# A change to a kernel

A Trainium2 kernel in raw Bass. Each change is traced through the code before it is run; then its result is given, and at the end why.

## The inputs

From the reference program:

~~~python
D_MODEL = 1024
BATCH = 1
SEQ = 512
DEPTH = 1
HEAD_DIM = 64
A_Q_HEADS = 8
A_KV_HEADS = 2
A_GROUP = A_Q_HEADS // A_KV_HEADS
B_GROUPS = ((128, 1), (512, 4), (2048, 16))
B_HEADS_PER_GROUP = 4
B_HEADS = B_HEADS_PER_GROUP * len(B_GROUPS)
GRID_W = 64
ROPE_THETA = 10000.0
Q_BLOCK = 128
N_EXPERTS = 16
EXPERT_FF = 1024
EC_CAPACITY_FACTOR = 2
NORM_EPS = 1e-6
NEG_INF = -1e30
A_Q_W = A_Q_HEADS * HEAD_DIM
A_KV_W = A_KV_HEADS * HEAD_DIM
B_W = B_HEADS * HEAD_DIM
B_OUT_W = B_HEADS_PER_GROUP * HEAD_DIM
N_IN = A_Q_W + 2 * A_KV_W + 3 * B_W + 2 * D_MODEL
kernel_name = "hybrid_gqa2drope_dilated_alibi_ecmoe"
_drawn_inputs = setup_inputs
def setup_inputs(seed: int = 0) -> dict:
    key = jax.random.key(seed)
    ks = jax.random.split(key, 16)
    f32 = jnp.float32
    nrm = lambda k, shape, fan_in: jax.random.normal(k, shape, f32) * (fan_in ** -0.5)
    gain = lambda k, shape: 1.0 + 0.02 * jax.random.normal(k, shape, f32)
    return {
        "x": jax.random.normal(ks[0], (BATCH, SEQ, D_MODEL), f32),
        "norm1_g": gain(ks[1], (DEPTH, D_MODEL)),
        "w_in": nrm(ks[2], (DEPTH, D_MODEL, N_IN), D_MODEL),
        "b_gates": 0.1 * jax.random.normal(ks[3], (DEPTH, 2 * D_MODEL), f32),
        "q_norm_g": gain(ks[4], (DEPTH, HEAD_DIM)),
        "k_norm_g": gain(ks[5], (DEPTH, HEAD_DIM)),
        "w_o_a": nrm(ks[6], (DEPTH, A_Q_W, D_MODEL), A_Q_W),
        "w_o_b": nrm(ks[7], (DEPTH, B_OUT_W, D_MODEL), B_OUT_W),
        "w_out": nrm(ks[8], (DEPTH, D_MODEL, D_MODEL), D_MODEL),
        "norm2_g": gain(ks[9], (DEPTH, D_MODEL)),
        "w_router": nrm(ks[10], (DEPTH, D_MODEL, N_EXPERTS), D_MODEL),
        "w_gate": nrm(ks[11], (DEPTH, N_EXPERTS, D_MODEL, EXPERT_FF), D_MODEL),
        "w_up": nrm(ks[12], (DEPTH, N_EXPERTS, D_MODEL, EXPERT_FF), D_MODEL),
        "w_down": nrm(ks[13], (DEPTH, N_EXPERTS, EXPERT_FF, D_MODEL), EXPERT_FF),
        "normf_g": gain(ks[14], (D_MODEL,)),
    }
def setup_inputs(seed=0):
    import zlib
    import numpy as np
    out = dict(_drawn_inputs(seed))
    spreads = {}
    factors = {'norm1_g': 7.175,
     'b_gates': 7.675,
     'q_norm_g': 8.0,
     'k_norm_g': 8.0,
     'norm2_g': 3.278,
     'normf_g': 2.876}
    for name, (base, spread) in spreads.items():
        noise = np.random.default_rng([zlib.crc32(name.encode()), seed]).standard_normal(out[name].shape)
        drawn = base * np.exp(spread * noise) if base else spread * noise
        out[name] = __import__('jax').numpy.asarray(drawn.astype(out[name].dtype))
    for name, factor in factors.items():
        out[name] = (out[name] * factor).astype(out[name].dtype)
    return out
~~~

## The kernel

This version passes the check below. Parts that the changes do not touch are left out, as marked.

~~~python
import math
from contextlib import ExitStack
import numpy as np
import concourse.bass as bass
from concourse import mybir
ALU = mybir.AluOpType
ACT = mybir.ActivationFunctionType
F32 = mybir.dt.float32
F32R = mybir.dt.float32r
I32 = mybir.dt.int32
AX = mybir.AxisListType.X
P = 128
SEQ = 512
D = 1024
NT = SEQ // P
KC = D // P
# ... lines 17 to 25 left out
CAP = 2 * SEQ // NE
EPS = 1e-6
# ... lines 28 to 46 left out
SCALE = HD ** -0.5
SLOPES = [2.0 ** (-8.0 * (i + 1) / B_HEADS) for i in range(B_HEADS)]
# ... lines 49 to 56 left out
def encoder_block(nc, x, norm1_g, w_in, b_gates, q_norm_g, k_norm_g, w_o_a, w_o_b, w_out, norm2_g,
# ... lines 58 to 80 left out
    ident = sb("ident", [P], 104)
# ... lines 82 to 109 left out
    x2 = sb("x2", [NT, D], 80)
    out_hi = sb("out_hi", [HALF_OUT, KC, P], W0, F32R)
    out_lo = sb("out_lo", [HALF_OUT, KC, P], W0 + 16, F32R)
    squares2 = sb("squares2", [D], 105.5)
    h2T = sb("h2T", [2, KC, P], 96)
# ... lines 115 to 135 left out
    HALF = KC // 2
    PART = HALF // 2
# ... lines 138 to 149 left out
    xinT = sb("xinT", [KC, 2 * CAP], 96)
    pick = sb("pick", [NT, 2, CAP], 100, F32R)
    act = sb("act", [2, SEQ], 105.5)
    xin_next = sb("xin_next", [SEQ], 102)
# ... lines 154 to 171 left out
    g2_rows = small[:, 192:200]
    bg = small[:, 16:32]
    ssq, rstd = small[:, 32:36], small[:, 36:40]
    neg_half = small[:, 40:80]
# ... lines 176 to 178 left out
    ssq_half = small[:, 184:192]
    gq, gk = sb("gq", [HD], W0 + 70), sb("gk", [HD], W0 + 70.25)
    with ExitStack() as ctx:
        def sem(name):
            return ctx.enter_context(nc.semaphore(name))
        psum = ctx.enter_context(nc.psum_tensor("psum", [P, 8, 512], F32))
        bank = [psum[:, i, :] for i in range(8)]
# ... lines 186 to 191 left out
        tp = bank[4:8]
# ... lines 193 to 245 left out
        sumsq2 = sem("sumsq2")
        rstd2 = sem("rstd2")
        xn_hi_done = sem("xn_hi_done")
        xn_lo_done = sem("xn_lo_done")
        x2_turned = sem("x2_turned")
        h2T_act_done = sem("h2T_act_done")
        h2T_dve_done = sem("h2T_dve_done")
# ... lines 253 to 272 left out
        gathered = sem("gathered")
        xin_read = sem("xin_read")
        xin_turned = sem("xin_turned")
        xin_done = sem("xin_done")
# ... lines 277 to 303 left out
        groups += [("res", p, c) for p in (0, 1) for c in range(NT)] + [("res", 2, NT - 1)]
        g_at = {g: n for n, g in enumerate(groups)}
        bank_of = [n % 4 for n, g in enumerate(groups) if g[0] == "tok"]
        bank_of += [3, 5, 3, 5, 3, 5, 3] + [6, 0, 1, 2, 3] + [6, 6] + [i % 4 for i in range(2 * KC - 2)]
        bank_of += [i % 4 for i in range(NT)] + [i % 2 for i in range(NT + 1)]
        logit_bank = (2, 3, 2, 3)
        by_act = [g[0] in ("tok", "gate") for g in groups]
        NA = A_HEADS * NT
        RES0 = g_at[("res", 0, 0)]
        N_COL = 2 * NG * 2
        N_TOK = 4 * NT
        def raw_home(n):
# ... lines 316 to 355 left out
        LAST_DOWN = N_PARTS - 8
# ... lines 357 to 362 left out
        def wait_part_used(eng, m):
            eng.wait_ge(w_slot_used[place_of(m)], PART * turn_of(m) + (1 if m >= LAST_DOWN else PART))
        def wait_place_free(eng, m):
            if turn_of(m):
                eng.wait_ge(w_slot_used[place_of(m)], PART * turn_of(m))
        def wait_row_free(eng, m, row):
            eng.wait_ge(w_slot_used[place_of(m)], PART * (turn_of(m) - 1) + row + 1)
# ... lines 370 to 380 left out
        Q_BANKS, K_BANK = (0, 1, 3, 0), 2
# ... lines 382 to 384 left out
        def halves_of(hh):
            return slice(HD * hh, HD * hh + HD), slice(HD - HD * hh, 2 * HD - HD * hh)
        def turned_q(c, hh):
            return tp[Q_BANKS[c]][halves_of(hh)[0], :].rearrange("p (h i) -> p h i", i=P)
# ... lines 389 to 398 left out
        def wait_row_sum(eng, f):
            eng.wait_ge(scattered, 8 * (PAIRS - 1) + f + 1)
# ... lines 401 to 408 stand in the diff
        def pieces_done(c, n=None):
            return sum(pieces(i) for i in range(c)) + (pieces(c) if n is None else n)
# ... lines 411 to 434 left out
        def _(sp):
# ... lines 436 to 463 left out
            def load_part(m):
# ... lines 465 to 467 left out
                half, piece = divmod(m, 2)
                if m >= LAST_DOWN:
                    half, piece = LAST_DOWN // 2 + 2 * (m % 2), (m - LAST_DOWN) // 2
                if m >= LAST_DOWN + 4:
                    f, piece = divmod(m - LAST_DOWN - 4, 2)
# ... lines 473 to 487 left out
                sp.dma_start(wslot[place][:, :, :].rearrange("p k n -> p (k n)"),
                             rows_of(half)[:, n * piece:n * piece + n]).then_inc(w_slot_in[place], 16)
            def load_rows(m):
                half, piece = divmod(m, 2)
# ... lines 492 to 506 left out
            for n in range(len(strips)):
# ... lines 508 to 515 left out
                if strips[n] == ("out", D // P - 1):
                    sp.wait_ge(branch_done, 2 * KC)
                    for c in range(NT):
                        sp.dma_start(x2[:, c, :], x_t[:, c, :]).then_inc(x_tile_in[c], 16)
# ... lines 520 to 535 left out
            sp.wait_ge(sumsq2, 2)
            sp.wait_ge(x2_turned, 2)
# ... lines 538 to 542 left out
            sp.wait_ge(sumsq2, NT + 1)
            sp.wait_ge(x2_turned, NT + 1)
# ... lines 545 to 555 left out
            sp.dma_start(out_rows, x2[:, :, :].rearrange("p c d -> p (c d)")).then_inc(out_written, 16)
# ... lines 557 to 559 left out
        def _(pool):
            pool.memset(neg_half, -0.5).then_inc(neg_half_set, 1)
# ... lines 562 to 564 left out
            def settle(ins):
                ins.then_inc(pool_step, 1)
                steps[0] += 1
                pool.wait_ge(pool_step, steps[0])
            def power(sums, into, n, width, done):
                settle(pool.tensor_scalar(into, sums, 1.0 / width, EPS, ALU.mult, ALU.add))
                pool.tensor_tensor(into, into, neg_half[:, 0:n], ALU.pow).then_inc(done, 1)
            def power_of_sum(c):
                pool.wait_ge(ssq3, c + 1)
                settle(pool.tensor_scalar(rstd[:, c:c + 1], ssq[:, c:c + 1], 1.0, EPS, ALU.mult, ALU.add))
                pool.tensor_tensor(rstd[:, c:c + 1], rstd[:, c:c + 1], neg_half[:, 0:1], ALU.pow).then_inc(rstd3, 1)
            def rstd_of_x(c):
                pool.wait_ge(sumsq_done, c + 1)
                power(ssq[:, c:c + 1], rstd[:, c:c + 1], 1, D, rstd_done)
            for c in range(NT):
                rstd_of_x(c)
            w = A_HEADS + A_KV
            for c in range(NT):
                pool.wait_ge(a_sumsq, c + 1)
# ... lines 584 to 593 stand in the diff
            pool.memset(same_row[:, :, :, 0], 0.0).then_inc(masks_set, 1)
            pool.memset(same_row[:, :, :, 1:NT], 1.0).then_inc(masks_set, 1)
            pool.iota(row_steps[:, :], [[1, NT]], base=0, channel_multiplier=NT).then_inc(masks_set, 1)
            pool.wait_ge(aff_done, NT)
            for n, (c, h) in enumerate(LOW_BY_POOL):
                pool.wait_ge(xn_hi_done, c + 1)
                cols = slice(SEQ * h, SEQ * h + SEQ)
                pool.tensor_tensor(xn_lo[:, c, cols].rearrange("p (k i) -> p k i", k=HALF),
                                   x2[:, c, cols].rearrange("p (i k) -> p k i", k=HALF),
# ... lines 603 to 611 left out
            pool.tensor_tensor(ssq_half[:, 2:3], ssq_half[:, 2:3], neg_half[:, 0:1], ALU.pow).then_inc(rstd3, 1)
# ... lines 613 to 617 left out
        def _(act_):
            act_.dma_start(g1_row[0:1, :], norm1_g).then_inc(g1_in, 16)
            act_.dma_start(ident[:, :], identity).then_inc(ident_in, 16)
            def square_x(c):
# ... lines 622 to 624 left out
                act_.activation(squares[:, :], x_in[:, c, :], ACT.Square,
                                accum_out=ssq[:, c:c + 1]).then_inc(sumsq_done, 1)
            def high_hT(c):
                width = KC // pieces(c)
# ... lines 629 to 633 left out
            def split_hi(n):
# ... lines 635 to 641 left out
                raw, hi, _ = parts_of(n)
                act_.activation(hi, raw, ACT.Copy).then_inc(w_hi_done, 1)
# ... lines 644 to 650 left out
            for dst, src in ((gq, q_norm_g), (gk, k_norm_g)):
                act_.dma_start(dst[:, :], src[0].partition_broadcast(P)).then_inc(rope_parts_in, 16)
# ... lines 653 to 659 left out
            def read_tok(kind, p, c):
                n = g_at[("tok", kind, p, c)]
                src = bank[bank_of[n]][:, 0:P * (2 if (kind, p) in (("a", 0), ("v", 4)) else 4)]
                act_.wait_ge(proj_done, n + 1)
                if kind == "v":
                    width = src.shape[1]
                    act_.activation(vB[:, c, P * p:P * p + width], src, ACT.Copy).then_inc(proj_read_act, 1)
                elif p == 0:
                    act_.activation(zA[:, c, 0:4, :], src.rearrange("p (h d) -> p h d", d=HD),
                                    ACT.Copy).then_inc(proj_read_act, 1)
                else:
                    act_.activation(zA[:, c, 4:10, :], src[:, 0:3 * P].rearrange("p (h d) -> p h d", d=HD), ACT.Copy)
                    act_.activation(vA[:, c, :], src[:, 3 * P:4 * P], ACT.Copy).then_inc(proj_read_act, 1)
            def high_q(c):
                act_.wait_ge(a_turned, c + 1)
                for hh in range(2):
                    act_.activation(qA[halves_of(hh)[0], hh:A_HEADS:2, P * c:P * c + P], turned_q(c, hh), ACT.Copy,
                                    scale=SCALE).then_inc(a_hi_done, 1)
            def high_k(kv):
                act_.wait_ge(a_turned, NT)
                half, other = halves_of(kv)
                for v, rows in enumerate((half, other)):
                    act_.activation(kA[rows, kv, v, :], tp[K_BANK][half, :], ACT.Copy).then_inc(a_hi_done, 1)
# ... lines 683 to 710 left out
            def soft_exp(u, width, src):
                act_.wait_ge(nmax_done, u + 1)
                wait_probs_free(act_, u)
                act_.activation(probs_of(u)[:, 0:width], src, ACT.Exp, bias=column(nmax, u),
                                scale=1.0 if u < NA else -1.0,
                                accum_out=column(rsum, u)).then_inc(exp_done, 1)
# ... lines 717 to 728 left out
            def read_o(i):
                act_.wait_ge(pv_done, i + 1)
                act_.activation(oT_hi[:, i, :], tp[2][:, :], ACT.Copy).then_inc(o_hi_done, 1)
            def high_col(g, hh):
                _, kind, grp, hp = col_groups[g]
                act_.wait_ge(proj_done, N_TOK + g + 1)
                src = bank[bank_of[N_TOK + g]]
                half = slice(HD * hh, HD * hh + HD)
                other = slice(HD - HD * hh, 2 * HD - HD * hh)
                if kind == "q":
                    last = act_.activation(q_of(hp, hh, grp)[half, :], src[half, :], ACT.Copy,
                                           scale=SCALE / SLOPES[2 * hp + hh])
# ... lines 741 to 800 left out
            for j in range(KC):
# ... lines 802 to 814 left out
                    split_hi(at[("wo", j)] + RING)
                act_.wait_ge(merged, j + 1)
                act_.activation(mT[:, :, 0, j, :], m_a[:, :].rearrange("p (c i) -> p c i", i=P), ACT.Copy)\
# ... lines 818 to 834 stand in the diff
                    act_.wait_ge(logits_done, c - 1)
# ... lines 836 to 841 stand in the diff
                                accum_out=ssum[:, c:c + 1]).then_inc(sexp_done, 1)
            def high_xn(c):
                tile_summed(act_, c)
                act_.activation(xn_hi[:, c, :].rearrange("p (h k i) -> p h k i", h=2, k=HALF),
                                x2[:, c, :].rearrange("p (h i k) -> p h k i", h=2, k=HALF), ACT.Copy)\
                    .then_inc(xn_hi_done, 1)
            def read_four_parts():
                act_.wait_ge(four_parts_done, 1)
                act_.activation(four_parts[:, :, :].rearrange("p c i -> p (c i)"), bank[logit_bank[1]][:, P:3 * P],
                                ACT.Copy).then_inc(four_parts_read, 1)
            def read_two(c):
# ... lines 853 to 861 stand in the diff
            act_.activation(aff_parts[:, :, :, 2, 0], rstd[:, :].unsqueeze(2).to_broadcast([P, NT, PAIRS]), ACT.Copy)\
                .then_inc(aff_hi_done, 1)
            def high_sum(c):
                act_.wait_ge(added, 8 * (PAIRS - 2) + 2 * c + 2)
                act_.activation(sum_hi[:, c, :], x2[:, c, :], ACT.Copy).then_inc(sum_hi_done, 1)
            def square_tile_sum(c):
                act_.wait_ge(scattered, 8 * (PAIRS - 1))
                if c:
# ... lines 870 to 881 stand in the diff
                wait_part_used(act_, part_at(i // 2, w_gate, 1, i % 2, HALF - 1))
                if i >= 2:
                    act_.wait_ge(act_turned, i - 1)
                act_.wait_ge(slot_aff_done, 4 * (i // 2 + 1))
                act_.activation(act[:, i % 2, :], bank[2 * (i % 2)][:, :], ACT.Sigmoid,
                                scale=slot_vals[:, i // 2 % 2, i % 2, 2:3]).then_inc(sig_done, 1)
            def read_act(i):
                act_.wait_ge(act_turned, i + 1)
                act_.activation(actT[:, i % 2, :, :],
                                bank[2 * (i % 2)][:, :].rearrange("p (k i) -> p k i", i=P),
                                ACT.Copy).then_inc(actT_done, 1)
            def high_y(p, e):
# ... lines 894 to 896 left out
                for f in range(2):
                    act_.activation(y_hi[CAP * e:CAP * e + CAP, SEQ * f:SEQ * f + SEQ],
                                    bank[4 + e][CAP * f:CAP * f + CAP, :], ACT.Copy).then_inc(y_hi_done, 1)
            def square_rows(f):
                wait_row_sum(act_, f)
                act_.activation(junk[:, f, :], row_sum(f), ACT.Square, scale=D ** -0.5,
                                accum_out=ssq_half[:, f:f + 1]).then_inc(ssq3, 1)
# ... lines 904 to 915 stand in the diff
                    for f in range(2):
                        act_.wait_ge(gf_spread, f + 1)
                        act_.activation(gf[:, SEQ * f:SEQ * f + SEQ], bank[2 + f][:, :], ACT.Copy).then_inc(gf_done, 1)
# ... lines 919 to 941 left out
            act_.activation(rows[:, 0:SEQ], rows[:, 0:SEQ], ACT.Copy, scale=ssq_half[:, 2:3]).then_inc(fin_act_done, 1)
        @block.tensor
        def _(pe):
# ... lines 945 to 952 left out
            def turn_x(c):
                width = KC // pieces(c)
# ... lines 955 to 969 left out
            def res_steps(p, c, k0, k1, parts_done=None):
                n, (first, width) = g_at[("res", p, c)], res_part(p, c)
                if k0 == 0:
                    wait_split(pe, at[("out", first + width - 1)])
# ... lines 974 to 983 left out
            def tok_group(kind, i, c, k0=0, k1=KC):
                n, cols, parts = g_at[("tok", kind, i, c)], slice(P * c, P * c + P), tok_parts(kind, i)
                width = parts[0].shape[1]
                if k0 == 0:
                    wait_split(pe, at[(kind, i + width - 1)])
# ... lines 989 to 1018 left out
            def first_group(c):
                s = at[("a", 0)]
                n, cols = g_at[("tok", "a", 0, c)], slice(P * c, P * c + P)
                into = bank[bank_of[n]][:, 0:2 * P]
# ... lines 1023 to 1183 left out
            for j in range(KC):
# ... lines 1185 to 1193 left out
                for b, (k0, k1) in enumerate(((0, OA), (OA, OA + OB))):
                    for k in range(k0, k1):
                        mm = split_product(tp[2 * (j % 2) + b][:, :], k - k0, k1 - k0,
# ... lines 1197 to 1199 left out
            def turn_x2(c, p=None, k0=0, k1=KC):
                tile_summed(pe, c, p)
                if c >= 2 and k0 == 0:
                    pe.wait_ge(h2T_act_done, c - 1)
                    pe.wait_ge(h2T_dve_done, c - 1)
                for k in range(k0, k1):
                    t = pe.transpose(tp[2 * (c % 2) + k // HALF][:, P * (k % HALF):P * (k % HALF) + P],
# ... lines 1207 to 1213 stand in the diff
                for k in range(k0, k1):
                    mm = pe.matmul(bank[logit_bank[c]][:, 0:NE], h2T[:, c % 2, k, :], w_rt[:, k, :],
                                   start=(k == 0), stop=(k == KC - 1))
                if k1 == KC:
                    mm.then_inc(logits_done, 1)
            def route_two():
                pe.wait_ge(h2T_act_done, 2)
                pe.wait_ge(h2T_dve_done, 2)
                pe.wait_ge(w_rt_gap_set, 1)
                for k in range(KC):
                    j = k % 4
                    mm = pe.matmul(bank[logit_bank[1]][32 * j:32 * j + 32, P:3 * P], w_rt_wide[:, k, :],
                                   h2T[:, 0:2, k, :], start=(k < 4), stop=(k >= 4))
# ... lines 1227 to 1253 left out
            route(2)
            turn_x2(3, 1, 0, KC - 2)
            res_steps(2, 3, 0, KC)
# ... lines 1257 to 1263 stand in the diff
            keep_clock(4)
            pe.wait_ge(aff_done, NT)
            turn_aff(1).then_inc(route_turned, 1)
# ... lines 1267 to 1271 left out
            pe.transpose(bank[2][:, 0:NE], joined[0:NE, CAP - 1:CAP].to_broadcast([NE, P]), ident[0:NE, 0:NE])\
# ... lines 1273 to 1281 left out
            def gather_slots(p, into):
# ... lines 1283 to 1287 left out
                for c in range(NT):
                    mm = pe.matmul(into[:, 0:6], pick[:, c, :, :], aff_parts[:, c, p, :, :],
                                   start=(c == 0), stop=(c == NT - 1))
                mm.then_inc(slots_gathered, 1)
            def gather_first(c, n):
                cols = slice(2 * P * n, 2 * P * n + 2 * P)
                for part in (xn_hi, xn_lo):
                    mm = pe.matmul(bank[6 + n][:, 0:2 * P], pick[:, c, :, :], part[:, c, cols],
# ... lines 1296 to 1312 stand in the diff
                    for part in (xn_hi, xn_lo):
                        mm = pe.matmul(bank[6 + f][:, :], pick[:, c, :, :], part[:, c, cols],
                                       start=(c == 0 and part is xn_hi), stop=(c == NT - 1 and part is xn_lo))
                mm.then_inc(gathered, 1)
            def turn_xin(p, f):
                pe.wait_ge(xin_read, xin_count(p, f))
                for k in range(HALF):
                    t = pe.transpose(bank[6 + f][:, P * k:P * k + P], xin_of[f][:, P * k:P * k + P], ident[:, :])
                t.then_inc(xin_turned, 1)
            def turn_pick(p, into):
                for c in range(NT):
                    t = pe.transpose(into[:, P * c:P * c + P],
                                     pick[:, c, :, :].rearrange("p a s -> p (a s)").bitcast(F32),
                                     ident[:, :])
                t.then_inc(give_turned, 1)
            def gate_up(p, e, h, between):
                if p or h:
                    pe.wait_ge(xin_done, xin_count(p, h))
# ... lines 1331 to 1339 left out
                if p == e == h == 0:
                    steps.sort(key=lambda step: step[1] // PART)
                for step, (n, k) in enumerate(steps):
# ... lines 1343 to 1350 stand in the diff
                                       wslot[place_of(m)][:, k % PART, SEQ * f:SEQ * f + SEQ],
                                       start=(h == 0 and k == 0), stop=(h == 1 and k == HALF - 1))
                    mm.then_inc(w_slot_used[place_of(m)], 1)
                    between(2 * HALF * h + step)
            def turn_act(i):
                pe.wait_ge(act_done, i + 1)
                for k in range(NT):
                    part = act[:, i % 2, :].rearrange("p (i k) -> p k i", k=NT)[:, k, :]
                    t = pe.transpose(bank[2 * (i % 2)][:, P * k:P * k + P], part, ident[:, :])
# ... lines 1360 to 1382 left out
            def scatter(p, tiles):
                pe.wait_ge(give_done, p + 1)
                pe.wait_ge(y_lo_done, 4 * p + 4)
                for c in tiles:
                    for f in range(2):
                        if c >= 2:
                            pe.wait_ge(added, 8 * p + 2 * (c - 2) + f + 1)
                        elif c and p + 1 < PAIRS:
                            pe.wait_ge(xin_done, xin_count(p + 1, f))
# ... lines 1392 to 1400 left out
                gather_first(c, 0)
            for c in range(NT - 1):
# ... lines 1403 to 1412 stand in the diff
                    if step == 5 and p > 1:
                        scatter(p - 1, (0, 1))
# ... lines 1415 to 1425 left out
            def pair_rows(into):
                pe.wait_ge(pick_done, NT + PAIRS - 1)
                for c in range(NT):
                    pe.matmul(into[:, 0:P], pick[:, c, :, :], pick[:, c, :, :], start=(c == 0), stop=(c == NT - 1),
# ... lines 1430 to 1519 left out
        def _(dve):
            steps = [0]
            def settle(ins):
                ins.then_inc(dve_step, 1)
                steps[0] += 1
                dve.wait_ge(dve_step, steps[0])
            dve.memset(ones[:, :], 1.0).then_inc(ones_set, 1)
            def norm_x(c):
                dve.wait_ge(rstd_done, c + 1)
                width = D // pieces(c)
                for n in range(pieces(c)):
# ... lines 1531 to 1533 left out
                    dve.scalar_tensor_tensor(x_in[:, c, cols], x_in[:, c, cols], rstd[:, c:c + 1], g1_wide[:, cols],
                                             ALU.mult, ALU.mult).then_inc(x_normed, 1)
# ... lines 1536 to 1557 left out
            for n, g in enumerate((gq, gk)):
# ... lines 1559 to 1561 left out
                for b in range(2):
                    dst = rope_t[:, n, 1, :, :].rearrange("p c (a b i) -> p c a b i", a=2, b=2)[:, :, :, b, :]
                    src = rope_in[:, 1, :, :].rearrange("p c (a b i) -> p c a b i", a=2, b=2)[:, :, :, b, :]
# ... lines 1565 to 1568 left out
            def low_q(c):
                for hh in range(2):
# ... lines 1571 to 1573 left out
                    dve.scalar_tensor_tensor(q[other, :, cols], turned_q(c, hh), SCALE, q[half, :, cols].bitcast(F32),
                                             ALU.mult, ALU.subtract).then_inc(a_lo_done, 1)
            def low_k(kv):
                dve.wait_ge(a_hi_done, a_read("k", kv))
                half, other = halves_of(kv)
                src, high = tp[K_BANK][half, :], kA[half, kv, 0, :].bitcast(F32)
                dve.tensor_tensor(kA[half, kv, 1, :], src, high, ALU.subtract).then_inc(a_lo_done, 1)
                dve.tensor_tensor(kA[other, kv, 0, :], src, high, ALU.subtract).then_inc(a_lo_done, 1)
# ... lines 1582 to 1584 left out
            for c in range(NT):
# ... lines 1586 to 1591 left out
                dve.tensor_reduce(ssqA[:, NH * c:NH * c + NH], t1[:, :, :], AX, ALU.add).then_inc(a_sumsq, 1)
            dve.wait_ge(a_sumsq, NT)
            for c in range(NT):
# ... lines 1595 to 1613 left out
                dve.tensor_tensor(rotated[:, c % 2, :, :], t1[:, :, :], t2[:, :, :], ALU.add).then_inc(a_rotated, 1)
# ... lines 1615 to 1621 left out
            def norm_probs(u, width):
# ... lines 1623 to 1625 left out
                dve.tensor_scalar(p, p, column(rinv, u), None, ALU.mult).then_inc(probs_normed, 1)
# ... lines 1627 to 1630 left out
            def low_col(g, hh):
                _, kind, grp, hp = col_groups[g]
                dve.wait_ge(col_hi_done, 2 * g + hh + 1)
                src = bank[bank_of[N_TOK + g]]
# ... lines 1635 to 1699 left out
            for j in range(KC):
# ... lines 1701 to 1718 left out
                dve.tensor_tensor(m_a[:, :], m_a[:, :], m_b[:, :], ALU.add).then_inc(merged, 1)
# ... lines 1720 to 1726 left out
            def add_residual(p, c):
# ... lines 1728 to 1731 left out
                first, width = res_part(p, c)
                part = x2[:, c, P * first:P * (first + width)]
                dve.tensor_tensor(part, part, bank[bank_of[n]][:, 0:P * width], ALU.add).then_inc(proj_read_dve, 1)
            def read_h2(c, n=None, k0=HALF, k1=KC):
                dve.wait_ge(x2_turned, c + 1 if n is None else n)
                if c >= 2 and k0 == HALF:
                    dve.wait_ge(logits_done, c - 1)
                dve.tensor_copy(h2T[:, c % 2, k0:k1, :],
                                tp[2 * (c % 2) + 1][:, P * (k0 - HALF):P * (k1 - HALF)]
                                .rearrange("p (k i) -> p k i", i=P)).then_inc(h2T_dve_done, 1)
            def route_max(c):
                dve.wait_ge(logits_done, c + 1)
                settle(dve.tensor_reduce(smax[:, c:c + 1], bank[logit_bank[c]][:, 0:NE], AX, ALU.max, negate=True))
                dve.wait_ge(rstd2, c + 1)
                dve.tensor_scalar(logit[:, c, :], bank[logit_bank[c]][:, 0:NE], smax[:, c:c + 1], rstd[:, c:c + 1],
                                  ALU.add, ALU.mult).then_inc(smax_done, 1)
# ... lines 1748 to 1771 left out
            read_h2(0)
            read_h2(1)
# ... lines 1774 to 1777 left out
            read_h2(2)
# ... lines 1779 to 1783 left out
            read_h2(3, NT, HALF, KC - 2)
            route_norm(1)
            route_max(2)
# ... lines 1787 to 1793 stand in the diff
            dve.tensor_tensor_scan(later[:, 1:P], ident[:, 0:P - 1], ident[:, 0:P - 1], 0.0, ALU.add, ALU.max)\
                .then_inc(later_done, 1)
            dve.wait_ge(route_turned, 1)
            lanes = slice(0, LANES)
            row = bank[0][lanes, 0:SEQ // 2]
            for r in range(CAP // 8):
                eight = best[lanes, 8 * r:8 * r + 8]
                settle(dve.max(eight, row))
# ... lines 1802 to 1805 left out
            settle(dve.tensor_copy(other[0:NE, :], best[32:32 + NE, :]))
# ... lines 1807 to 1813 left out
            settle(dve.tensor_tensor(above[:, 1, :, :], values, bound, ALU.is_equal))
            flat = [t[:, :, :, :].rearrange("p a e c -> p (a e c)") for t in (same_row, above, within)]
            dve.tensor_tensor_scan(flat[2], flat[0], flat[1], 0.0, ALU.mult, ALU.add).then_inc(within_done, 1)
# ... lines 1817 to 1819 left out
            settle(dve.tensor_tensor(rank[:, :, :, :].rearrange("p a e c -> p (a e) c"),
                                     within[:, :, :, :].rearrange("p a e c -> p (a e) c").bitcast(F32),
                                     bank[1][:, 0:2 * NE].unsqueeze(2).to_broadcast(wide), ALU.add))
            settle(dve.tensor_tensor(rank[:, :, :, :], rank[:, :, :, :], above[:, :, :, :], ALU.mult))
            dve.tensor_tensor(pos[:, :, :].rearrange("p c e -> p e c"), rank[:, 0, :, :], rank[:, 1, :, :], ALU.add)\
                .then_inc(pos_done, 1)
            dve.wait_ge(pos_done, 1)
            def make_pick(p, tiles=range(NT)):
                part = slice(tiles[0], tiles[-1] + 1)
                wide = [P, len(tiles), 2, CAP]
                place = slot_id[:, :].unsqueeze(1).unsqueeze(1).to_broadcast(wide)
                own = pos[:, part, 2 * p:2 * p + 2].unsqueeze(3).to_broadcast(wide)
# ... lines 1832 to 1842 stand in the diff
                gain = g2_rows[:, HALF * f:HALF * f + HALF].unsqueeze(2).to_broadcast([P, HALF, P])
                dve.tensor_tensor(xinT[:, HALF * f:HALF * f + HALF, :],
                                  bank[6 + f][:, :].rearrange("p (k i) -> p k i", i=P), gain, ALU.mult)\
                    .then_inc(xin_done, 1)
            def read_slots(p, src):
                dve.wait_ge(slots_gathered, p + 1)
                for e in range(2):
                    for f in range(2):
                        dve.tensor_reduce(slot_vals[CAP * f:CAP * f + CAP, p % 2, e, :],
                                          src[CAP * e:CAP * e + CAP, 0:6].rearrange("p (v s) -> p v s", s=2),
                                          AX, ALU.add).then_inc(slot_aff_done, 1)
                dve.wait_ge(slot_aff_done, 4 * (p + 1))
                vals = slot_vals[:, p % 2, :, :].rearrange("p e v -> p (e v)")
                dve.tensor_tensor(slot_fac[:, p % 2, :], vals[:, 0:5:4], vals[:, 2:6:3], ALU.mult)\
                    .then_inc(slot_fac_done, 1)
            def read_give(p, src):
                dve.wait_ge(give_turned, p + 1)
                dve.tensor_copy(give[:, p % 2, :], src[:, :]).then_inc(give_done, 1)
            def read_pairing(src):
# ... lines 1862 to 1865 left out
                dve.scalar_tensor_tensor(row_at[CAP:P, :], repeated[CAP:P, :], float(NO_ROW), src[CAP:P, P:P + 1],
                                         ALU.mult, ALU.add).then_inc(give_done, 1)
            def activate(i):
                a = act[:, i % 2, :]
                dve.wait_ge(sig_done, i + 1)
                dve.scalar_tensor_tensor(a, bank[2 * (i % 2)][:, :], slot_vals[:, i // 2 % 2, i % 2, 2:3], a,
                                         ALU.mult, ALU.mult).then_inc(silu_half, 1)
# ... lines 1873 to 1876 left out
                dve.scalar_tensor_tensor(a, a, slot_fac[:, i // 2 % 2, i % 2:i % 2 + 1], bank[2 * (i % 2) + 1][:, :],
                                         ALU.mult, ALU.mult).then_inc(act_done, 1)
# ... lines 1879 to 1884 left out
            def add(p, tiles=range(NT)):
                for n in range(2 * tiles[0], 2 * tiles[-1] + 2):
# ... lines 1887 to 1890 left out
                    if p:
                        dve.tensor_tensor(part, part, bank[added_bank(c, f)][:, :], ALU.add).then_inc(added, 1)
# ... lines 1893 to 1896 left out
                    dve.tensor_tensor(by_rows(c, f, x2), bank[added_bank(c, f)][:, :].rearrange("p (i k) -> p i k", k=HALF),
                                      by_parts(c, f, xn_hi), ALU.add).then_inc(added, 1)
# ... lines 1899 to 1902 left out
            def add_low_rows():
                dve.wait_ge(added, 2 * NT)
                for n in range(2 * NT):
                    c, f = divmod(n, 2)
                    last = dve.tensor_tensor(by_rows(c, f, x2), by_rows(c, f, x2), by_parts(c, f, xn_lo), ALU.add)
# ... lines 1908 to 1915 stand in the diff
            dve.tensor_tensor(aff_parts[:, :, :, 0:2, 1], aff[:, :, :].rearrange("p c (q e) -> p c q e", e=2),
                              aff_parts[:, :, :, 0:2, 0].bitcast(F32), ALU.subtract)
            dve.tensor_tensor(aff_parts[:, :, :, 2, 1], rstd[:, :].unsqueeze(2).to_broadcast([P, NT, PAIRS]),
# ... lines 1919 to 1921 left out
            for p in range(PAIRS):
                if p == 2:
                    add_low_rows()
                if p > 1:
                    add(p - 1, (0, 1))
                if p == PAIRS - 1:
                    add(p - 1, (2, 3))
# ... lines 1929 to 1956 left out
            def gain_rows(f):
                cols = slice(SEQ * f, SEQ * f + SEQ)
                dve.wait_ge(ssq3, NT + f + 1)
                dve.tensor_tensor(rows[:, cols], row_sum(f), gf[:, cols], ALU.mult).then_inc(gained, 1)
# ... lines 1961 to 1966 left out
            dve.tensor_copy(last_y[:, SEQ:D], bank[5][:, :]).then_inc(y_lo_done, 1)
# ... lines 1968 to 1974 left out
            dve.tensor_scalar(rows[:, SEQ:D], rows[:, SEQ:D], ssq_half[:, 2:3], None, ALU.mult).then_inc(fin_done, 1)
# ... lines 1976 to 2016 left out
~~~

## The check

Each version is built for the chip and then run in the instruction-level simulator with its race detector on. The run must end, and the outputs must be finite and agree with the reference within bounds. A version can fail by a data race, a semaphore race, a deadlock, NaN or inf, wrong values, a read of memory that it has not written, or a refusal by the build. The simulator fills memory that was never written with NaN and refuses most reads of bytes that still belong to an earlier tile.

## Change 1, to the kernel above

~~~diff
--- before.py
+++ after.py
@@ -401,8 +401,11 @@
         LOW_BY_POOL = [(2, 1), (3, 0), (3, 1)]
         def added_bank(c, f):
             return 4 + 2 * (c % 2) + f
+        FIRST_PIECES = ((0, 1, 4), (1, 1, 3), (2, 2, 5))
+        def gathered_count(p, f):
+            return 2 * p + f + 2
         def xin_count(p, f):
-            return 2 * p + f + 2
+            return 2 * p + f + len(FIRST_PIECES)
         HALVED = 2
         def pieces(c):
             return 2 if c < HALVED else 1
@@ -584,10 +587,11 @@
                 power(ssqA[:, w * c:w * c + w], rstdA[:, w * c:w * c + w], w, HD, a_rstd)
             for c in range(NT):
                 pool.wait_ge(sumsq2, c + 1)
-                if c == NT - 1:
-                    pool.wait_ge(sumsq2, NT + 1)
-                    settle(pool.tensor_tensor(ssq[:, c:c + 1], ssq[:, c:c + 1], ssq_half[:, 0:1], ALU.add))
-                power(ssq[:, c:c + 1], rstd[:, c:c + 1], 1, D, rstd2)
+                if c < NT - 1:
+                    power(ssq[:, c:c + 1], rstd[:, c:c + 1], 1, D, rstd2)
+            pool.wait_ge(sumsq2, NT + 1)
+            settle(pool.tensor_scalar(rstd[:, NT - 1:NT], ssq_half[:, 0:1], ssq[:, NT - 1:NT], EPS, ALU.add, ALU.add))
+            pool.tensor_tensor(rstd[:, NT - 1:NT], rstd[:, NT - 1:NT], neg_half[:, 0:1], ALU.pow).then_inc(rstd2, 1)
             pool.wait_ge(logits_done, NT)
             pool.memset(all_rows[:, :].bitcast(F32), 1.0).then_inc(masks_set, 1)
             pool.memset(later[:, 0:1].bitcast(F32), 0.0).then_inc(masks_set, 1)
@@ -818,17 +822,18 @@
                     .then_inc(m_hi_done, 1)
             for n in range(len(strips) - RING, len(strips)):
                 split_hi(n)
-            def square_x2(n, c, p, cols, into):
+            def square_x2(n, c, p, cols, into, scale=1.0):
                 tile_summed(act_, c, p)
                 if n:
                     act_.wait_ge(sumsq2, n)
-                act_.activation(squares2[:, cols], x2[:, c, cols], ACT.Square, accum_out=into).then_inc(sumsq2, 1)
+                act_.activation(squares2[:, cols], x2[:, c, cols], ACT.Square, scale=scale, accum_out=into)\
+                    .then_inc(sumsq2, 1)
             def square_tile(c):
                 square_x2(c, c, None, slice(0, D), ssq[:, c:c + 1])
             def square_most(c):
-                square_x2(c, c, 1, slice(0, D - 2 * P), ssq[:, c:c + 1])
+                square_x2(c, c, 1, slice(0, D - 2 * P), ssq[:, c:c + 1], D ** -0.5)
             def square_rest(c):
-                square_x2(c + 1, c, None, slice(D - 2 * P, D), ssq_half[:, 0:1])
+                square_x2(c + 1, c, None, slice(D - 2 * P, D), ssq_half[:, 0:1], D ** -0.5)
             def read_h2(c):
                 act_.wait_ge(x2_turned, c + 1)
                 if c >= 2:
@@ -836,6 +841,9 @@
                 act_.activation(h2T[:, c % 2, 0:HALF, :],
                                 tp[2 * (c % 2)][:, :].rearrange("p (k i) -> p k i", i=P), ACT.Copy)\
                     .then_inc(h2T_act_done, 1)
+            def read_last_h2():
+                act_.wait_ge(x2_turned, NT + 1)
+                act_.activation(h2T[:, 1, KC - 1, :], tp[3][:, P * (HALF - 1):P * HALF], ACT.Copy).then_inc(h2T_act_done, 1)
             def route_exp(c):
                 act_.wait_ge(smax_done, c + 1)
                 act_.activation(logit[:, c, :], logit[:, c, :], ACT.Exp,
@@ -853,9 +861,11 @@
                 read_four_parts()
             for step, c in ((square_tile, 0), (square_tile, 1), (read_h2, 0), (read_h2, 1), (high_xn, 0),
                             (read_two, 0), (high_xn, 1), (square_tile, 2), (route_exp, 0), (read_h2, 2), (route_exp, 1),
-                            (high_xn, 2), (read_h2, 3), (square_most, 3), (route_exp, 2), (square_rest, 3),
-                            (route_exp, 3), (high_xn, 3)):
+                            (high_xn, 2), (read_h2, 3), (square_most, 3), (route_exp, 2), (square_rest, 3)):
                 step(c)
+            read_last_h2()
+            route_exp(3)
+            high_xn(3)
             act_.wait_ge(aff_done, NT)
             act_.activation(aff_parts[:, :, :, 0:2, 0], aff[:, :, :].rearrange("p c (q e) -> p c q e", e=2), ACT.Copy)
             act_.wait_ge(rstd2, NT)
@@ -870,12 +880,13 @@
                     act_.wait_ge(ssq3, c)
                 act_.activation(tile_squares[:, :], x2[:, c, :], ACT.Square, scale=D ** -0.5,
                                 accum_out=ssq[:, c:c + 1]).then_inc(ssq3, 1)
-            def read_first_xin(n):
-                act_.wait_ge(gathered, n + 1)
-                act_.activation(xin_next[:, 2 * P * n:2 * P * n + 2 * P], bank[6 + n][:, 0:2 * P], ACT.Copy)\
-                    .then_inc(xin_read, 1)
+            def read_first_xin(piece):
+                k, width, _ = FIRST_PIECES[piece]
+                act_.wait_ge(gathered, k // 2 + 1)
+                act_.activation(xin_next[:, P * k:P * (k + width)], bank[6 + k // 2][:, P * (k % 2):P * (k % 2 + width)],
+                                ACT.Copy).then_inc(xin_read, 1)
             def read_xin(p, f):
-                act_.wait_ge(gathered, xin_count(p, f))
+                act_.wait_ge(gathered, gathered_count(p, f))
                 act_.wait_ge(xin_turned, xin_count(p, f) - 2)
                 act_.activation(xin_of[f][:, :], bank[6 + f][:, :], ACT.Copy).then_inc(xin_read, 1)
             def sigmoid(i):
@@ -904,12 +915,12 @@
             def read_last_y():
                 wait_part_used(act_, last_part(1, 0, HALF - 1, 1))
                 act_.activation(last_y[:, 0:SEQ], bank[4][:, :], ACT.Copy).then_inc(y_hi_done, 1)
-            read_first_xin(0)
-            read_first_xin(1)
+            for piece in range(len(FIRST_PIECES)):
+                read_first_xin(piece)
             read_xin(0, 1)
             for p in range(PAIRS):
                 if p == PAIRS - 1:
-                    act_.wait_ge(gathered, xin_count(p, 1))
+                    act_.wait_ge(gathered, gathered_count(p, 1))
                     act_.dma_start(gf_row[0:1, :], normf_g).then_inc(gf_in, 16)
                     high_sum(0)
                     high_sum(1)
@@ -1207,7 +1218,7 @@
                                      x2[:, c, P * k:P * k + P], ident[:, :])
                 t.then_inc(x2_turned, 1)
             def route(c, k0=0, k1=KC):
-                pe.wait_ge(h2T_act_done, c + 1)
+                pe.wait_ge(h2T_act_done, c + 1 + (k0 == KC - 1))
                 pe.wait_ge(h2T_dve_done, c + 1 + (k0 >= KC - 2))
                 if c >= 2:
                     pe.wait_ge(smax_done, c - 1)
@@ -1257,7 +1268,8 @@
             route(3, 0, 3)
             turn_x2(3, 2, KC - 2, KC)
             route(3, 3, KC - 2)
-            route(3, KC - 2, KC)
+            route(3, KC - 2, KC - 1)
+            route(3, KC - 1, KC)
             pe.wait_ge(masks_set, 1)
             pe.wait_ge(aff_done, 2)
             turn_aff(0)
@@ -1296,17 +1308,18 @@
                                    start=(c == 0 and part is xn_hi), stop=(c == NT - 1 and part is xn_lo))
                 if c == NT - 1:
                     mm.then_inc(gathered, 1)
-            def turn_first_xin(n):
-                pe.wait_ge(xin_read, n + 1)
-                for k in range(2):
-                    t = pe.transpose(bank[4 + n][:, P * k:P * k + P],
-                                     xin_next[:, 2 * P * n + P * k:2 * P * n + P * k + P], ident[:, :])
+            def turn_first_xin(piece):
+                k, width, into = FIRST_PIECES[piece]
+                pe.wait_ge(xin_read, piece + 1)
+                for i in range(width):
+                    t = pe.transpose(bank[into][:, P * i:P * i + P], xin_next[:, P * (k + i):P * (k + i) + P],
+                                     ident[:, :])
                 t.then_inc(xin_turned, 1)
             def gather(p, f):
                 if p >= 2:
                     pe.wait_ge(added, 8 * (p - 1))
                 if p == 0:
-                    pe.wait_ge(xin_read, 2)
+                    pe.wait_ge(xin_read, len(FIRST_PIECES))
                     pe.wait_ge(xn_lo_pool, 3)
                 cols = slice(SEQ * f, SEQ * f + SEQ)
                 for c in range(NT):
@@ -1343,8 +1356,8 @@
                     m = part_at(p, (w_gate, w_up)[n], h, e, k)
                     if k % PART == 0:
                         wait_part_in(pe, m)
-                    if p == e == h == 0 and k % PART == 0:
-                        pe.wait_ge(xin_done, k // PART + 1)
+                    if p == e == h == 0:
+                        pe.wait_ge(xin_done, min(k, 2) + 1)
                     for f in range(2):
                         mm = pe.matmul(bank[2 * e + n][CAP * f:CAP * f + CAP, :],
                                        xinT[:, HALF * h + k, CAP * e:CAP * e + CAP],
@@ -1403,10 +1416,11 @@
                 gather_first(c, 1)
             turn_first_xin(0)
             gather_first(NT - 1, 1)
+            turn_first_xin(1)
             def between_gates(p):
                 def first(step):
                     if step == 1:
-                        turn_first_xin(1)
+                        turn_first_xin(2)
                     if step == 9:
                         gather_slots(0, bank[5])
                 def others(step):
@@ -1787,7 +1801,7 @@
             low_xn(2, 0)
             add_residual(2, 3)
             route_norm(2)
-            read_h2(3, NT + 1, KC - 2, KC)
+            read_h2(3, NT + 1, KC - 2, KC - 1)
             route_max(3)
             route_norm(3)
             dve.wait_ge(masks_set, 5)
@@ -1832,11 +1846,12 @@
                 if p:
                     dve.wait_ge(give_turned, p)
                 dve.tensor_tensor(pick[:, part, :, :], place, own, ALU.is_equal).then_inc(pick_done, 1)
-            def read_first_turned(n):
-                dve.wait_ge(xin_turned, n + 1)
-                gain = g2_rows[:, 2 * n:2 * n + 2].unsqueeze(2).to_broadcast([P, 2, P])
-                dve.tensor_tensor(xinT[:, 2 * n:2 * n + 2, :],
-                                  bank[4 + n][:, 0:2 * P].rearrange("p (k i) -> p k i", i=P), gain, ALU.mult)\
+            def read_first_turned(piece):
+                k, width, src = FIRST_PIECES[piece]
+                dve.wait_ge(xin_turned, piece + 1)
+                gain = g2_rows[:, k:k + width].unsqueeze(2).to_broadcast([P, width, P])
+                dve.tensor_tensor(xinT[:, k:k + width, :],
+                                  bank[src][:, 0:P * width].rearrange("p (k i) -> p k i", i=P), gain, ALU.mult)\
                     .then_inc(xin_done, 1)
             def read_turned_xin(p, f):
                 dve.wait_ge(xin_turned, xin_count(p, f))
@@ -1908,8 +1923,8 @@
                 settle(last)
             for c in range(NT):
                 make_pick(0, [c])
-            read_first_turned(0)
-            read_first_turned(1)
+            for piece in range(len(FIRST_PIECES)):
+                read_first_turned(piece)
             dve.wait_ge(masks_set, 6)
             dve.tensor_copy(row_ids[:, :, :], row_steps[:, :].unsqueeze(2).to_broadcast([P, NT, 2]))
             dve.wait_ge(aff_hi_done, 1)
~~~

### Trace

1. The hunks in order.
 - (a) `FIRST_PIECES` = (k, width, bank) = (0,1,4), (1,1,3), (2,2,5); new `gathered_count` = 2p+f+2; `xin_count` becomes 2p+f+3.
 - (b) Pool: the last tile's rstd takes one `tensor_scalar` with a pointer scalar.
 - (c) Act: squares of tile 3 scaled by D**-0.5; new `read_last_h2` reads bank 7, columns 384:512.
 - (d) Act order: `read_last_h2`, `route_exp(3)`, `high_xn(3)`.
 - (e) Act: `read_first_xin` by piece, `read_xin` on `gathered_count`.
 - (f) PE: `route` wait, route(3) split into k=6 and k=7.
 - (g) PE: `turn_first_xin` by piece, `gather`, `gate_up` waits, call sites.
 - (h) Vector: `read_h2(3, NT+1, 6, 7)`, `read_first_turned` by piece.

2. Arithmetic of (b). Formerly rstd = ((s1+s2)/D + EPS)^-0.5. The squares now carry scale D**-0.5 inside Square, so each accumulator holds s/D. The new line forms `ssq_half[:,0:1] + ssq[:,3] + EPS`, then pow -0.5. Same value. `rstd[:, NT-1:NT]` is written by a settled instruction before the pow reads it. Operands are SBUF [P,1] float32, and scalar1 as an AP with an immediate scalar2 is an ordinary form; the Vector side uses an AP scalar in `tensor_scalar` too, in `route_max`. Whether Pool takes it has no contrary statement, and pointer scalars are ordinary operands.

3. Does any other reader use ssq[:,3] or `ssq_half[:,0:1]` from this phase? The printed lines show only `power` and the removed add. Later `square_tile_sum` and `square_rows(0)` rewrite them, after scattering, far behind rstd2. `sumsq2` counts: tiles 0,1,2 give 3, most gives 4, rest gives 5. Pool formerly waited 4 at c=3, then 5; the loop still waits 4, then 5. rstd2 still reaches 4. Pool's `steps` counter: `settle` increments once per call, so dropping one settle keeps the numbers consistent.

4. `square_rest(3)` waits `tile_summed(act_, 3, None)` and sumsq2 ≥ 4. Unchanged.

5. h2T for tile 3. `turn_x2(3, 1, 0, 6)` increments `x2_turned` to 4 and `turn_x2(3, 2, 6, 8)` to 5. k=6 and 7 land in tp[3] = bank 7 at columns 256:384 and 384:512. Vector `read_h2(3, 5, 6, 7)` writes h2T[:,1,6,:] from tp[3][:, 256:384]. Act writes h2T[:,1,7,:] from tp[3][:, 384:512]. All eight chunks are covered.

6. Could Act and Vector read bank 7 together? The Trainium skill's PSUM page says any two engines on one bank and quadrant at once raise a collision, reads against reads included. Both new readers wait only on `x2_turned` ≥ 5: Vector for `read_h2(3, NT + 1, KC - 2, KC - 1)` and Act for `read_last_h2`. Vector's wait: `dve.wait_ge(x2_turned, n)`; its `if c >= 2 and k0 == HALF` is false for k0=6. Act's wait: `act_.wait_ge(x2_turned, NT + 1)` and nothing on `h2T_dve_done`. Both are [P,128] reads over all four quadrants of bank 7.

7. Is there an indirect order? Before it Act runs `route_exp(2)`, waiting smax_done 3, and `square_rest(3)`. Vector runs `route_max(2)`, smax_done 3, then `low_xn(2,0)`, `add_residual(2,3)`, `route_norm(2)`, then the read. `add_residual(2,3)` completes x2's last columns, which `tile_summed(act_,3,None)` awaits and which the PE's turn 2 also needs. `route_norm(2)` presumably waits for sexp of tile 2, before Act's `square_rest`. So Act is ordered behind the residual, not behind Vector's bank-7 read, and Vector's read is not ordered behind Act's. The two can overlap in time.

8. Does the base already pair Act and Vector on one bank? `read_h2` on Act takes tp[2*(c%2)] and Vector takes the other bank: deliberately split. But `read_four_parts` reads logit bank 3 and `turned_q`, `high_col`/`low_col` order Act before Vector through semaphores. `square`-type shared reads are always chained (`low_k` waits a_hi_done; `activate` waits sig_done). The convention supports that this read pair is unordered where others are ordered. Whether the race detector flags two reads depends on it counting a bank conflict; the check's wording names a PSUM bank conflict among data races.

9. Timing of the overlap. After `x2_turned` reaches 5, Act is busy in `square_rest` (256 columns, needs the same residual) and may also be in the wait. PE's transposes of k=6,7 start when the residual lands, as `square_rest` does. Transposes take a few hundred ns; `square_rest` costs by the ScalarE page about 186 + 0.833·256 ≈ 400 ns. The two waits then pass close together, so overlap is likely, and an order-based detector needs no timing at all.

10. `route(3,6,7)`: waits h2T_act_done ≥ 4 and h2T_dve_done ≥ 5. Vector counts: 0,1,2,3 give 4, the last gives 5. `route(3,7,8)`: h2T_act_done ≥ 5. Act counts: reads 0..3 give 4, `read_last_h2` 5. Increment to `logits_done` only at k1 == KC. `start` at k=0 and `stop` at k=7 hold. Act's new read precedes `route_exp(3)`, which needs `smax_done` 4 from logits 4, so no cycle.

11. Later waits on `h2T_act_done` elsewhere are `turn_x2` c-1 and `route_two` at 2, both early, untouched. Bank 7 is next written by `gather_first(c, 1)`, well after logits and masks; closed by h2T counts awaited on PE.

12. First pieces. gather_first(·,0) fills bank 6 columns 0:256, (·,1) bank 7 columns 0:256. Pieces: piece 0 waits gathered 1, reads bank 6 [0:128]; piece 1 waits gathered 1, reads [128:256]; piece 2 (k=2) waits gathered 2, reads bank 7 [0:256] into xin_next[256:512]. Good. PE may be writing bank 7 while Act reads bank 6: different banks.

13. Bank 3 for piece 1. It held four parts and logits, all read before aff. Gates write bank[2e+n]: bank 3 is expert 1's up bank, reached after e=0. For e=1 the first step that writes bank 3 needs Vector's read of bank 3; with p=e=h=0 already waiting xin_done ≥ 3 at k=2,3, that read is past. Bank 3's four-parts reader finished before `aff_done`. Closed by `pe.wait_ge(xin_done, min(k, 2) + 1)`.

14. The sorted first steps: key k//2 with n outer gives k=0,1 for gate then 0,1 for up; waits 1, 2, 1, 2, fine. turn_first_xin(2) comes at step 1, before any k=2 wait at step 4, so no deadlock; piece 0 and 1 are transposed earlier. Act's three reads precede `read_xin(0,1)`: gathered_count(0,1)=3, xin_turned ≥ xin_count−2 = 2. Bank 7 → xin_of[1] reuse: the buffer index is partly unseen, but piece 0..1 turned and two-behind spacing matches the shift of one. `turn_xin(0,1)` waits xin_read 4 = xin_count(0,1). Vector `read_turned_xin(0,1)` waits xin_turned 4. Consistent.

15. Riskiest remaining: `read_xin(1,0)` overwriting xin_next needs xin_turned ≥ 3, i.e. piece 2 done: 5−2=3. Closed.

16. Weighing. Values, counts and deadlocks hold. The single open place is bank 7, read by Act (columns 384:512) and Vector (256:384) after the same `x2_turned` value with no semaphore between. It is unordered on every schedule and near-simultaneous in time. The forecast is a PSUM bank conflict reported as a data race.

Verdict before the run: it fails with a data race (chance of passing: 27 in 100).

### Result

The version failed with a data race.

~~~text
PsumBankConflict: PSUM bank conflict (core 0): Activation READ(psum) and the earlier DVE READ(psum) both use PSUM bank 7, partitions 0-31, and nothing orders them: the earlier instruction is DVE instruction #394 and engine Activation is only synchronized with DVE instructions through #391.
Prior Instruction I-6478 : DVE TensorCopy wait:S[x2_turned]>=5 out=[dt.float32@h2T_95_set+1792:[[2048, 128], [1, 128]]] in=[dt.float32@psum_set+3840:[[4096, 128], [1, 128]]]  update:S[h2T_dve_done]++1
Current Instruction I-1424 : ACT Activation wait:S[x2_turned]>=5 out=[dt.float32@h2T_95_set+1920:[[2048, 128], [1, 128]]] in=[dt.float32@psum_set+3968:[[4096, 128], [1, 128]], 0, 1, 0] func=ActivationFunctionType.Copy  update:S[h2T_act_done]++1
~~~

## Trying a fix

Step 6 found this fault. Activation I-1424 and DVE I-6478 both read bank 7 after `x2_turned` reaches 5, and Activation is synchronized only through DVE instruction #391, short of #394. `read_last_h2` needs the wait for `h2T_dve_done` at `NT + 1`, the count of Vector's last read.

~~~diff
--- before.py
+++ after.py
@@ -844,4 +844,5 @@
             def read_last_h2():
                 act_.wait_ge(x2_turned, NT + 1)
+                act_.wait_ge(h2T_dve_done, NT + 1)
                 act_.activation(h2T[:, 1, KC - 1, :], tp[3][:, P * (HALF - 1):P * HALF], ACT.Copy).then_inc(h2T_act_done, 1)
             def route_exp(c):
~~~

The fifth increment of `h2T_dve_done` comes from Vector's last tile read, so the two reads of bank 7 become ordered. Vector reaches it without anything from `read_last_h2` on: `route_norm(2)` likely needs only `route_exp(2)`, which Activation issues earlier. `route_max(3)` follows logits that already need both reads, so no cycle forms. The remaining risk is a fault hidden behind this one, in the first pieces' use of bank 3 or of `xin_of[1]`, where some lines are left out. Chance of passing: 84 in 100.

The patched version passed the check.

The run confirms the cause for the check; the patched version was not run on a chip. It cures the fault, for Act's read now waits for Vector's. It gives up the overlap of those two reads and keeps the change's split between the engines. What the forecast says of `route_norm(2)` rests on left-out lines.

## Why change 1 failed

Before the change Vector alone read both chunks from bank 7, with `read_h2(3, NT + 1, KC - 2, KC)`, so no second engine needed ordering there. The columns are now disjoint, but the deciding rule, from the Trainium skill's PSUM page, goes by bank and quadrant, reads against reads included. A shared wait on the transposes orders neither read behind the other.

The fault could show on a chip as well: the PSUM page measured a ScalarE read together with a VectorE read raising `PSUM_COLLISION` (status 1004), mostly with wrong data. This kernel was not run on one.

The trace in hindsight. The forecast was right, by the true cause. Steps 6 and 7 decided it.

One statement is false. Step 8 says that the check's wording names a PSUM bank conflict among data races. The printed check names only a data race; it was the message that showed a bank conflict counted as one. The forecast does not fall with it, since the result bore it out.

Step 7's "presumably waits for sexp of tile 2" is a guess, since `route_norm` is left out. Step 8's "always chained" rests on partly unseen readers. Step 9's transpose time is an estimate. Steps 13 to 15 lean on unseen lines, such as `xin_of`.

The result settles step 8's doubt whether the detector counts two reads. The patched version settles for the check step 2's doubt about Pool's pointer scalar, and the piece counts of steps 12 to 15.

To carry over. When a change gives part of a PSUM read to a second engine, compare the bank and the 32-partition quadrants of both reads, not the columns, and look for a semaphore that orders one read after the other; a shared wait on the producer does not.
